# A change to a kernel

A Trainium2 kernel in raw Bass. Each change is traced through the code before it is run; then its result is given, and at the end why.

## The inputs

From the reference program:

~~~python
D_MODEL = 1024
BATCH = 1
SEQ = 512
DEPTH = 2
CTX_LEN = 256
GRID_W = 64
MIX_WIDTH = D_MODEL
RET_HEADS = 4
RET_WIDTH = MIX_WIDTH // 4
RET_DV = RET_WIDTH // RET_HEADS
RET_DK = RET_DV // 2
GLA_HEADS = 4
GLA_WIDTH = MIX_WIDTH // 4
GLA_DV = GLA_WIDTH // GLA_HEADS
GLA_DK = GLA_DV // 2
GLA_RANK = 16
GLA_TAU = 16.0
GQA_WIDTH = MIX_WIDTH - RET_WIDTH - GLA_WIDTH
GQA_HEAD_DIM = 64
GQA_HEADS = GQA_WIDTH // GQA_HEAD_DIM
GQA_KV_HEADS = 2
GQA_GROUP = GQA_HEADS // GQA_KV_HEADS
D_FF = 4 * D_MODEL
SCAN_CHUNK = 64
Q_BLOCK = 128
ROPE_BASE = 10000.0
NORM_EPS = 1e-6
IN_SPLIT_SIZES = (RET_HEADS * RET_DK, RET_HEADS * RET_DK, RET_WIDTH, RET_WIDTH,
                  GLA_HEADS * GLA_DK, GLA_HEADS * GLA_DK, GLA_WIDTH, GLA_WIDTH, 2 * GLA_RANK,
                  GQA_WIDTH, GQA_KV_HEADS * GQA_HEAD_DIM, GQA_KV_HEADS * GQA_HEAD_DIM)
IN_WIDTH = sum(IN_SPLIT_SIZES)
kernel_name = 'hybrid_ret_gla_gqa_prefix_dit_block'
_drawn_inputs = setup_inputs
def setup_inputs(seed: int = 0) -> dict:
    key = jax.random.key(seed)
    ks = jax.random.split(key, 20)
    nrm = lambda k, shape, s: jax.random.normal(k, shape, jnp.float32) * s
    ret_logit0 = jnp.asarray(np.log(2.0 ** (5.0 + np.arange(RET_HEADS)) - 1.0), dtype=jnp.float32)
    return {
        'x': nrm(ks[0], (BATCH, SEQ, D_MODEL), 1.0),
        'c': nrm(ks[1], (BATCH, D_MODEL), 1.0),
        'ctx': nrm(ks[2], (BATCH, CTX_LEN, D_MODEL), 1.0),
        'c_ctx': nrm(ks[3], (D_MODEL,), 1.0),
        'mod_w': nrm(ks[4], (DEPTH, D_MODEL, 6 * D_MODEL), 0.5 * D_MODEL ** -0.5),
        'mod_b': nrm(ks[5], (DEPTH, 6 * D_MODEL), 0.01),
        'attn_norm_g': 1.0 + nrm(ks[6], (DEPTH, D_MODEL), 0.05),
        'mlp_norm_g': 1.0 + nrm(ks[7], (DEPTH, D_MODEL), 0.05),
        'w_in': nrm(ks[8], (DEPTH, D_MODEL, IN_WIDTH), D_MODEL ** -0.5),
        'w_out': nrm(ks[9], (DEPTH, MIX_WIDTH, D_MODEL), MIX_WIDTH ** -0.5),
        'ret_decay_logit': ret_logit0 + nrm(ks[10], (DEPTH, 2, RET_HEADS), 0.01),
        'gla_gate_w': nrm(ks[11], (DEPTH, 2, GLA_RANK, GLA_HEADS * GLA_DK), GLA_RANK ** -0.5),
        'gla_gate_b': nrm(ks[12], (DEPTH, 2, GLA_HEADS * GLA_DK), 0.1),
        'qk_norm_g': 1.0 + nrm(ks[13], (DEPTH, 2, GQA_HEAD_DIM), 0.05),
        'mlp_w1': nrm(ks[14], (DEPTH, D_MODEL, D_FF), D_MODEL ** -0.5),
        'mlp_w2': nrm(ks[15], (DEPTH, D_FF, D_MODEL), D_FF ** -0.5),
        'final_norm_g': 1.0 + nrm(ks[16], (D_MODEL,), 0.05),
    }
def setup_inputs(seed=0):
    import zlib
    import numpy as np
    out = dict(_drawn_inputs(seed))
    spreads = {}
    factors = {'attn_norm_g': 2.922, 'gla_gate_b': 8.0, 'qk_norm_g': 8.0}
    for name, (base, spread) in spreads.items():
        noise = np.random.default_rng([zlib.crc32(name.encode()), seed]).standard_normal(out[name].shape)
        drawn = base * np.exp(spread * noise) if base else spread * noise
        out[name] = __import__('jax').numpy.asarray(drawn.astype(out[name].dtype))
    for name, factor in factors.items():
        out[name] = (out[name] * factor).astype(out[name].dtype)
    return out
~~~

## The kernel

This version passes the check below. Parts that the changes do not touch are left out, as marked.

~~~python
from contextlib import ExitStack
import concourse.bass as bass
from concourse import mybir
F32 = mybir.dt.float32
F32R = mybir.dt.float32r
ALU = mybir.AluOpType
ACT = mybir.ActivationFunctionType
AX = mybir.AxisListType
P = 128
D = 1024
KT = D // P
CTX, LAT = 256, 512
T = CTX + LAT
TT = T // P
DEPTH = 2
# ... lines 16 to 18 left out
NFG = FF // D
EPS = 1e-6
RING = 4
SLAB = 256
# ... lines 23 to 29 left out
W_IN_SLABS = [(256, 256), (0, 256), (512, 256), (1024, 256), (1536, 32), (768, 256), (1280, 256),
              (2080, 256), (1568, 256), (1824, 256)]
(RET_V, RET_QK, RET_G, GLA_V, GLA_LOW, GLA_QK, GLA_G, ATT_KV, ATT_Q01, ATT_Q23) = range(10)
N_MOD = 6 * D // P
SH_A, SC_A, GT_A, SH_M, SC_M, GT_M = (KT * i for i in range(6))
COLS_C = 0
COLS_FG = 16
COLS_L = 24
L_MODB, L_AG, L_MG, L_QG, L_KG, L_GB, L_RD, L_N = 0, 48, 56, 64, 65, 66, 68, 70
def layer_program():
    win = [("w", "in", s) for s in range(len(W_IN_SLABS))]
    phases = {}
    phases["start"] = [("pm"[n % 2], 0, n) for n in range(8)]
    rest = [("m", 0, n) for n in range(8, 24)]
    mixed = []
    for s, slab in enumerate(win):
        mixed.append(slab)
        take = 2 if s < 6 else 1
        mixed += rest[:take]
        rest = rest[take:]
    assert not rest
# ... lines 51 to 59 stand in the diff
    return phases
# ... lines 61 to 90 stand in the diff
    repeats = {p: NFG if p.startswith("mlp") else 1 for p in order}
    first_slab, first_w, first_m = {}, {}, {}
    ns = nw = nm = 0
    is_mod = lambda s: s[0] != "w"
    for p in order:
        first_slab[p], first_w[p], first_m[p] = ns, nw, nm
        ns += repeats[p] * len(phases[p])
        nw += repeats[p] * sum(s[0] == "w" for s in phases[p])
        nm += repeats[p] * sum(is_mod(s) for s in phases[p])
    flat = [s[0] for p in order for _ in range(repeats[p]) for s in phases[p]]
    ctx = ExitStack()
    with ctx:
        def sb(name, shape, dt=F32, stack=ctx):
            return stack.enter_context(nc.sbuf_tensor(name, shape, dt))
        sems = {}
        def sem(name):
            if name not in sems:
                sems[name] = ctx.enter_context(nc.semaphore(name))
            return sems[name]
        xT = sb("xT", [P, KT, T])
        raw = sb("raw", [P, RING, KT, SLAB])
        w_hi = sb("w_hi", [P, 2, KT, P], F32R)
        w_lo = sb("w_lo", [P, 2, KT, P], F32R)
        rope = sb("rope", [P, 4, LAT])
        squares = sb("squares", [P, 5, P])
        cols = sb("cols", [P, COLS_L + DEPTH * L_N])
        gate_w = sb("gate_w", [32, DEPTH, 2, P])
        modv = sb("modv", [P, DEPTH, N_MOD, 2])
# ... lines 119 to 126 stand in the diff
            nsq = sb("nsq", [P, 2, T], F32, own)
            nacc = sb("nacc", [P, T], F32, own)
            nrs = sb("nrs", [P, T], F32, own)
        s_diag = sb("s_diag", [P, 2, NCH, 2 * DV])
        mask_f, mask_b, ident, ones, blocks = (squares[:, i, :] for i in range(5))
        with ExitStack() as own:
            g2 = sb("g2", [P, 2, T], F32, own)
            bcum = sb("bcum", [P, 2, T], F32, own)
            q_dec = sb("q_dec", [P, 2, T], F32, own)
            k_dec = sb("k_dec", [P, 2, T], F32, own)
            k2T = sb("k2T", [P, 2, TT, P], F32, own)
            state = sb("state", [P, 2, NCH, DV], F32, own)
            probs = sb("probs", [P, 2, 2, P], F32, own)
# ... lines 140 to 175 left out
        raw_ready = [sem(f"raw_ready{i}") for i in range(RING)]
        cols_ready, consts_ready, x_ready = sem("cols_ready"), sem("consts_ready"), sem("x_ready")
        w_hi_ready, w_lo_ready = sem("w_hi_ready"), sem("w_lo_ready")
        unit_done, unit_evacuated = sem("unit_done"), sem("unit_evacuated")
        mod_done, mod_evacuated = sem("mod_done"), sem("mod_evacuated")
        mod_acc_ready, mod_acc_step = sem("mod_acc_ready"), sem("mod_acc_step")
# ... lines 182 to 193 left out
        def phase_w(phase):
            return sum(s[0] == "w" for s in phases[phase])
        def at(phase, j, i):
            n = first_slab[phase] + j
            per = len(phases[phase])
            kinds = [s[0] for s in phases[phase]]
            assert repeats[phase] == 1 or per % RING == 0
            per_w = kinds.count("w")
            w = first_w[phase] + kinds[:j].count("w") + i * per_w
            m = first_m[phase] + j - kinds[:j].count("w") + i * (per - per_w)
            return n % RING, 16 * (n // RING + 1) + 16 * (per // RING) * i, 2 * w, m
        units_before_norm = {1: 2 * first_w["mlp0"], 2: 2 * first_w["in1"], 3: 2 * first_w["mlp1"],
# ... lines 206 to 210 left out
                return [(CTX, LAT, 0)]
            return [(0, 512, 0), (512, 256, 512)]
        CTX_UNITS = {(RET_V, 0), (RET_V, 1), (RET_QK, 1), (GLA_V, 0), (GLA_V, 1), (GLA_QK, 1), (GLA_LOW, 0), (ATT_KV, 0),
                     (ATT_KV, 1)}
        value_place = [4, 5, 6, 7, 7]
        turned = [ret_v[:, :, 0:P], ret_v[:, :, P:2 * P], gla_v[:, :, 0:P], gla_v[:, :, P:2 * P], att_v[:]]
        work = {p: work_items(phases[p]) for p in order}
        OUT_BANK, MAX_BANK = 6 * 512, 7 * 512
        def score_place(n):
            return psum[:, 3 * 512 * (n % 2):3 * 512 * (n % 2 + 1)]
        def attention_items(layer):
            return [(h, b, CTX // P if b == 0 else TT) for h in range(HQ) for b in range(layer, T // QB)]
        def before(layer, name):
# ... lines 224 to 231 stand in the diff
                split(phase, later[0][1], i, later[0][2])
            elif repeats[phase] > 1 and not (isinstance(i, int) and i == repeats[phase] - 1):
                split(phase, 0, i + 1, 0)
            elif order.index(phase) + 1 < len(order):
                split(order[order.index(phase) + 1], 0, 0, 0)
        def place_states(copy, h, dr):
            rows = slice(32 * h, 32 * h + 32)
            return copy(s_diag[rows, dr, :, DV * (h % 2):DV * (h % 2) + DV], state[rows, dr])
        def value_unit(layer, n):
            p = f"in{layer}"
            j = phases[p].index(("w", "in", (RET_V, RET_V, GLA_V, GLA_V, ATT_KV)[n]))
            return at(p, j, 0)[2] + (0, 1, 0, 1, 1)[n]
        def mod_number(phase, j):
            return j - [s[0] for s in phases[phase]][:j].count("w")
        block = ctx.enter_context(nc.Block())
        @block.sync
        def _(sp):
            sp.dma_start(cols[:], d["cols"]).then_inc(cols_ready, 16)
            sp.dma_start(squares[:], d["squares"]).then_inc(cols_ready, 16)
            def load(phase, j, i):
                item = phases[phase][j]
# ... lines 253 to 270 stand in the diff
                    src = d["mod_w"][item[1], item[2] + (4 * i if phase == "mlp0" else 0)]
                elif item[1] == "in":
                    c0, wd = W_IN_SLABS[item[2]]
                    dst, src = dst[:, 0:KT * wd], d["w_in"][layer, :, KT * c0:KT * (c0 + wd)]
                elif item[1] == "out":
# ... lines 276 to 282 stand in the diff
                    sp.compute_val(src.offset * 4)
                if n >= RING:
                    for sm, value in waits:
                        sp.wait_ge(sm, value)
# ... lines 287 to 293 stand in the diff
                    for j in range(len(phases[p])):
                        load(p, j, 0)
                        if p == "start" and j == 3:
                            sp.dma_start(xT[:], d["xT"]).then_inc(x_ready, 16)
                            sp.dma_start(gate_w[:], d["gate_w"]).then_inc(consts_ready, 16)
                            sp.dma_start(rope[:], d["rope"]).then_inc(consts_ready, 16)
            for k in range(KT):
                sp.wait_ge(sem("out_ready"), k + 1)
                sp.dma_start(d["out"][:, k, :], nout[:, k % 2, :]).then_inc(sem(f"out_stored{k % 2}"), 16)
            sp.wait_ge(sem("out_stored0"), 16 * KT // 2)
            sp.wait_ge(sem("out_stored1"), 16 * KT // 2)
        @block.tensor
        def _(pe):
            mm = nc.tensor.matmul
            def mod_slab(phase, j, i):
                slot, ready, _, m = at(phase, j, i)
                kind = phases[phase][j][0]
                if phase == "start" and j == 0:
                    pe.wait_ge(sem("silu_c_ready"), 1)
                if kind == "p":
                    pe.wait_ge(raw_ready[slot], ready)
                if phase != "start" or j >= 2:
# ... lines 316 to 326 stand in the diff
                    o = pair[3][:, 512 * par + 2 * t:512 * par + 2 * t + 2]
                    for k in range(KT):
                        last = mm(o, raw[:, slot, k, t * P:(t + 1) * P], silu_c[:, k, :], start=(k == 0), stop=(k == KT - 1))
                last.then_inc(mod_done, 1)
            def unit(phase, j, i, half, first):
                item = phases[phase][j]
                layer = int(phase[-1])
                _, _, u, _ = at(phase, j, i)
                u = u + half
                pe.wait_ge(w_lo_ready, u + 1)
                if not (phase == "in0" and j == 0):
                    pe.wait_ge(unit_evacuated, u - 1)
                par = half
                out = pair[par]
                a_hi, a_lo = (u_hi, u_lo) if item[1] == "2" else (h_hi, h_lo)
                m = 32 if units_of(item) == 1 else P
                for k in range(KT):
                    if first:
                        if item[1] == "2":
                            pe.wait_ge(u_lo_ready, (KT * NFG * layer + k + 1) + KT * i)
                        else:
                            nh = KT * h_count[phase] + k + 1
                            pe.wait_ge(h_lo_ready, nh)
                    for n, (w, a) in enumerate(((w_hi, a_hi), (w_hi, a_lo), (w_lo, a_hi))):
                        for t0, width, c0 in spans(layer, item, half):
                            last = mm(out[0:m, c0:c0 + width], w[:, par, k, 0:m], a[:, k, t0:t0 + width],
                                      start=(k == 0 and n == 0), stop=(k == KT - 1 and n == 2))
                last.then_inc(unit_done, 2 if units_of(item) == 1 else 1)
            h_count = {"in0": 0, "out0": 1, "mlp0": 2, "in1": 3, "out1": 4, "mlp1": 5}
            def turn_values(layer, n):
                u_made = value_unit(layer, n)
                pe.wait_ge(unit_evacuated, u_made + 1)
                if n or layer:
                    pe.wait_ge(sem("values_copied"), 5 * layer + n)
                for t in range(TT):
                    last = nc.tensor.transpose(pair[2][:, t * P:(t + 1) * P], y[:, value_place[n], t * P:(t + 1) * P], ident)
                last.then_inc(sem("values_turned"), 1)
            def products(phase, i=0):
                for kind, j, *half in work[phase]:
                    if kind == "t":
# ... lines 367 to 373 stand in the diff
                for t0, width in cuts(CTX if n >= 3 else 0):
                    last = mm(pair[2][:, t0:t0 + width], ones, nacc[:, t0:t0 + width], start=True, stop=True)
                last.then_inc(sem("norm_sum_ready"), 1)
            def scans(layer, ty):
                S = lambda name: sem(f"{name}_{layer}_{ty}")
                v = (ret_v, gla_v)[ty]
                first = 0 if layer == 0 else CTX // P
                if ty == 1:
                    pe.wait_ge(unit_evacuated, 2 * first_w[f"in{layer}"] + 20)
                    for dr in range(2):
                        if dr == 0:
                            pe.wait_ge(sem(f"y_done_{layer}_0"), 1)
# ... lines 386 to 416 left out
                def outputs(r):
# ... lines 418 to 426 left out
                    for c in (2 * t, 2 * t + 1):
                        for dr in range(2):
                            if c == (0, CTX // CH - 1)[dr]:
                                continue
# ... lines 431 to 451 left out
            def attention(layer):
# ... lines 453 to 462 left out
                items = attention_items(layer)
                def scores(n):
                    h, b, tiles = items[n]
# ... lines 466 to 470 left out
                    for k in range(tiles):
                        for m, kk in enumerate((kk_hi, kk_lo)):
# ... lines 473 to 484 left out
                def subtract_max(n):
                    pe.wait_ge(S("neg_diag_ready"), before(layer, "neg_diag_ready") + n + 1)
                    for k in range(items[n][2]):
# ... lines 488 to 490 left out
                def weigh(n, part):
                    h, b, tiles = items[n]
# ... lines 493 to 507 left out
                for n in range(len(items) + 2):
                    if n < len(items):
# ... lines 510 to 512 left out
                    if n + 1 < len(items):
# ... lines 514 to 516 left out
                    if n < len(items):
# ... lines 518 to 522 left out
            for layer in range(DEPTH):
                products(f"in{layer}")
                pe.wait_ge(unit_evacuated, 2 * first_w[f"in{layer}"] + 20)
                if layer == 0:
                    pe.wait_ge(mod_evacuated, first_m["out0"])
                scans(layer, 0)
                scans(layer, 1)
                attention(layer)
                products(f"out{layer}")
                norm_sum(2 * layer + 1)
                with pe.Fori(0, NFG - 1) as i:
                    products(f"mlp{layer}", i)
                products(f"mlp{layer}", NFG - 1)
                norm_sum(2 * layer + 2)
        @block.scalar
        def _(act):
            F = nc.scalar.activation
            def split_hi(phase, j, i, half):
                item = phases[phase][j]
                slot, ready, u, _ = at(phase, j, i)
                u = u + half
                act.wait_ge(raw_ready[slot], ready)
                if not (phase == "in0" and j == 0):
                    act.wait_ge(unit_done, u - 1)
                if units_of(item) == 1:
                    src = raw[:, slot].rearrange("p k c -> p (k c)")[:, 0:KT * 32].rearrange("p (k c) -> p k c", k=KT)
                    F(w_hi[:, 0, :, 0:32], src, ACT.Copy).then_inc(w_hi_ready, 2)
                else:
                    F(w_hi[:, half], raw[:, slot, :, half * P:(half + 1) * P], ACT.Copy).then_inc(w_hi_ready, 1)
            def run(phase, i=0):
                t_from = 0 if phase.endswith("0") else CTX
                layer = int(phase[-1]) if phase != "start" else 0
                for n, (kind, j, *half) in enumerate(work[phase]):
                    if kind == "t":
                        act.wait_ge(sem("values_turned"), 5 * layer + j + 1)
                        F(turned[j], pair[2][:, 0:T].rearrange("p (t c) -> p t c", t=TT), ACT.Copy).then_inc(
                            sem("values_copied"), 1)
                        continue
                    if kind != "u":
                        continue
                    half = half[0]
                    split_next(split_hi, phase, n, i)
                    item = phases[phase][j]
                    if item[1] == "1":
                        m = 2 * item[2] + half
                        cnt = (KT * NFG * layer + m + 1) + KT * i
                        _, _, u, _ = at(phase, j, i)
# ... lines 570 to 638 left out
            def attention(layer):
# ... lines 640 to 657 left out
                items = attention_items(layer)
                per = len(items) // 4
                def split_q(p):
                    act.wait_ge(S("q_ready"), before(layer, "q_ready") + p + 1)
                    if p >= 2:
                        act.wait_ge(S("att_scores_ready"), before(layer, "att_scores_ready") + per * (p - 1))
# ... lines 664 to 669 left out
                for n in range(len(items) + 2):
# ... lines 671 to 675 left out
                    if n < len(items):
                        act.wait_ge(S("shifted"), before(layer, "shifted") + n + 1)
                        width = QB * items[n][2]
# ... lines 679 to 683 left out
                    if n % per == 1 and n // per + 1 < HQ // 2:
                        split_q(n // per + 1)
            def root(S, layer, n, t_from):
                act.wait_ge(S("qsum_ready"), before(layer, "qsum_ready") + n + 1)
                if n >= 2:
                    act.wait_ge(S("qrs_used"), before(layer, "qrs_used") + n - 1)
                act_link(F(qrs[:, n % 2, t_from:], pair[n % 2][:, t_from:T], ACT.Ln, bias=EPS))
                F(qrs[:, n % 2, t_from:], qrs[:, n % 2, t_from:], ACT.Exp, scale=-0.5).then_inc(S("qrs_ready"), 1)
            def split_y(layer):
                t_from = 0 if layer == 0 else CTX
                act.wait_ge(sem("y_att_ready"), before(layer, "y_att_ready") + len(attention_items(layer)))
                for k in range(KT):
                    F(h_hi[:, k, t_from:], y[:, k, t_from:], ACT.Copy).then_inc(h_hi_ready, 1)
            nc.scalar.preload_act_table_set("natural_log_exp_and_others")
            act.wait_ge(cols_ready, 32)
            F(ones_r[:], ones, ACT.Copy).then_inc(sem("ones_r_ready"), 1)
            act.wait_ge(sem("ln_first"), 1)
            act_link(F(lgam[:, :, :], small[:, 0:4].rearrange("p (l d) -> p l d", l=2), ACT.Exp))
            F(lgam[:, :, :], lgam[:, :, :], ACT.Ln, bias=1.0).then_inc(sem("lgam_softplus"), 1)
            F(silu_c[:], cols[:, 0:16].rearrange("p (k s) -> p k s", s=2), ACT.Exp, scale=-1.0).then_inc(sem("exp_c_ready"), 1)
            split_hi("in0", 0, 0, 0)
            norm(0, False)
            for layer in range(DEPTH):
                run(f"in{layer}")
                scans(layer, 0)
                scans(layer, 1)
                attention(layer)
                split_y(layer)
                run(f"out{layer}")
                norm(2 * layer + 1, layer == 1)
                with act.Fori(0, NFG - 1) as i:
                    run(f"mlp{layer}", i)
                run(f"mlp{layer}", NFG - 1)
                norm(2 * layer + 2, layer == 1, final=(layer == 1))
        @block.vector
        def _(dve):
            V = nc.vector
            shuffles = {w: [(p // (2 * w)) * 2 * w + (p % (2 * w) + w) % (2 * w) for p in range(32)] for w in (8, 16)}
            def split_lo(phase, j, i, half):
                item = phases[phase][j]
                slot, ready, u, _ = at(phase, j, i)
                u = u + half
                dve.wait_ge(raw_ready[slot], ready)
                if units_of(item) == 1:
                    dve.wait_ge(w_hi_ready, u + 2)
                    src = raw[:, slot].rearrange("p k c -> p (k c)")[:, 0:KT * 32].rearrange("p (k c) -> p k c", k=KT)
                    V.tensor_tensor(w_lo[:, 0, :, 0:32], src, w_hi[:, 0, :, 0:32].bitcast(F32),
                                    ALU.subtract).then_inc(w_lo_ready, 2)
                else:
                    dve.wait_ge(w_hi_ready, u + 1)
                    V.tensor_tensor(w_lo[:, half], raw[:, slot, :, half * P:(half + 1) * P], w_hi[:, half].bitcast(F32),
                                    ALU.subtract).then_inc(w_lo_ready, 1)
            def in_target(s, half):
                if s == ATT_KV:
# ... lines 738 to 740 left out
                return y[:, {RET_V: 4, GLA_V: 6, RET_G: 0, GLA_G: 2, ATT_Q01: 4, ATT_Q23: 6}[s] + half]
            def evacuate(phase, j, i, half):
                item = phases[phase][j]
                layer = int(phase[-1])
                _, _, u, _ = at(phase, j, i)
                u = u + half
                ps = pair[half]
                sp = spans(layer, item, half)
                lat = len(sp) == 1
                if item[1] == "in":
                    if units_of(item) == 1:
# ... lines 752 to 756 left out
                    if item[2] in (ATT_KV, ATT_Q01, ATT_Q23):
                        turned_by_now = {ATT_KV: 4, ATT_Q01: 4, ATT_Q23: 5}[item[2]]
# ... lines 759 to 769 left out
                    dve.wait_ge(relu_ready, cnt)
                    full = u_full[:, half, t_from:]
                    V.tensor_tensor(full, full, ps[:, 0:T - t_from], ALU.mult).then_inc(unit_evacuated, 1)
                    dve.wait_ge(u_hi_ready, cnt)
                    V.tensor_tensor(u_lo[:, m, t_from:], full, u_hi[:, m, t_from:].bitcast(F32),
                                    ALU.subtract).then_inc(u_lo_ready, 1)
                    return
                gt = (GT_A if item[1] == "out" else GT_M) + m
                for t0, t1, s in ([] if lat else [(0, CTX, 1)]) + [(CTX, T, 0)]:
                    c0 = t0 - t_from
                    last = V.scalar_tensor_tensor(out=xT[:, m, t0:t1], in0=ps[:, c0:c0 + t1 - t0],
                                                  scalar=modv[:, layer, gt, s:s + 1], in1=xT[:, m, t0:t1],
                                                  op0=ALU.mult, op1=ALU.add)
# ... lines 783 to 801 stand in the diff
                            ins.then_inc(mod_acc_step, 1)
                ins.then_inc(mod_acc_ready, 1)
            def evacuate_mod(phase, j, i):
                item = phases[phase][j]
                _, _, _, m = at(phase, j, i)
                par = (first_m[phase] + mod_number(phase, j)) % 2
                dve.wait_ge(mod_done, m + 1)
                l = item[1]
                ps = pair[3][:, 512 * par:512 * par + 4].rearrange("p (t s) -> p t s", s=2)
                base = COLS_L + L_N * l + L_MODB
                n = item[2] + (4 * i if phase == "mlp0" else 0)
                if phase == "mlp0":
                    out = modv[:, l].rearrange("p (n t) s -> p n (t s)", t=2)[:, bass.ds(n, 1), :].rearrange("p n (t s) -> p (n t) s", s=2)
                    bias = cols[:, base:base + N_MOD].rearrange("p (n t) -> p n t", t=2)[:, bass.ds(n, 1), :]
                    bias = bias.rearrange("p n (t s) -> p (n t) s", s=1)
                else:
                    out = modv[:, l, 2 * n:2 * n + 2, :]
                    bias = cols[:, base + 2 * n:base + 2 * n + 2].rearrange("p (t s) -> p t s", s=1)
                V.tensor_tensor(out, ps, bias.to_broadcast([P, 2, 2]), ALU.add).then_inc(mod_evacuated, 1)
# ... lines 821 to 842 stand in the diff
                t_from = CTX if lat_only else 0
                rows = slice(t_from, T)
                l, sc = n // 2, (SC_A, SC_M)[n % 2]
                if not final:
                    g = cols[:, COLS_L + L_N * l + (L_AG, L_MG)[n % 2]:][:, 0:KT].rearrange("p (k s) -> p k s", s=1)
                    dve.wait_ge(mod_evacuated, {0: 8, 1: 24, 2: 48, 3: 48}[n])
                    dve_link(V.scalar_tensor_tensor(out=gain[:], in0=modv[:, l, sc:sc + KT, :], scalar=1.0,
                                                    in1=g.to_broadcast([P, KT, 2]), op0=ALU.add, op1=ALU.mult))
                for k in range(1, KT):
                    dve.wait_ge(sem("norm_sq_ready"), KT * n + k + 1)
                    a = nsq[:, 0, rows] if k == 1 else nacc[:, rows]
                    ins = V.tensor_tensor(nacc[:, rows], a, nsq[:, k % 2, rows], ALU.add)
                    ins.then_inc(sem("norm_sq_used"), 2 if k == 1 else 1)
                    dve.wait_ge(sem("norm_sq_used"), KT * n + k + 1)
                dve.wait_ge(sem("norm_rs_ready"), n + 1)
                for k in range(KT):
                    if final:
# ... lines 860 to 864 left out
                        continue
# ... lines 866 to 886 left out
            def rotate(x, table, width, done=None):
# ... lines 888 to 892 left out
                if done is None:
# ... lines 894 to 984 left out
            def attention(layer):
# ... lines 986 to 1005 left out
                items = attention_items(layer)
                per = len(items) // 4
# ... lines 1008 to 1014 left out
                def largest(n):
                    dve.wait_ge(S("att_scores_ready"), before(layer, "att_scores_ready") + n + 1)
                    width = QB * items[n][2]
                    V.tensor_reduce(mx[:, n % 2], score_place(n)[:, 0:width].rearrange("p (k q) -> p q k", q=QB), AX.X,
                                    ALU.max).then_inc(S("mx_ready"), 1)
                def negate_max(n):
                    dve.wait_ge(S("mx_turned"), before(layer, "mx_turned") + n + 1)
                    top = small[:, 2 * (n % 2):2 * (n % 2) + 2]
# ... lines 1023 to 1030 left out
                def take_out(n):
                    h, b, _ = items[n]
# ... lines 1033 to 1040 left out
                for n in range(len(items) + 2):
                    if n < len(items):
                        negate_max(n)
                    if n + 1 < len(items):
# ... lines 1045 to 1047 left out
                    if n % per == 1 and n // per + 1 < HQ // 2:
                        split_q(n // per + 1)
                dve.wait_ge(S("y_att_ready"), before(layer, "y_att_ready") + len(items))
# ... lines 1051 to 1056 left out
            V.memset(small[:], 0.0).then_inc(sem("small_clear"), 1)
            dve.wait_ge(sem("small_clear"), 1)
            dve.wait_ge(cols_ready, 32)
            for l in range(DEPTH):
                rd = COLS_L + L_N * l + L_RD
                last = V.scalar_tensor_tensor(out=small[:, 2 * l:2 * l + 2], in0=cols[:, rd:rd + 2], scalar=-1.0,
                                              in1=cols[:, rd:rd + 2], op0=ALU.mult, op1=ALU.min)
            last.then_inc(sem("ln_first"), 1)
            dve.wait_ge(sem("exp_c_ready"), 1)
            dve_link(V.tensor_scalar(silu_c[:], silu_c[:], 1.0, None, ALU.add))
            dve_link(V.reciprocal(silu_c[:], silu_c[:]))
            V.tensor_tensor(silu_c[:], silu_c[:], cols[:, 0:16].rearrange("p (k s) -> p k s", s=2),
                            ALU.mult).then_inc(sem("silu_c_ready"), 1)
            dve.wait_ge(sem("lgam_softplus"), 1)
            for l in range(DEPTH):
                rd = COLS_L + L_N * l + L_RD
                dve_link(V.scalar_tensor_tensor(out=lgam[:, l, :], in0=cols[:, rd:rd + 2], scalar=0.0, in1=lgam[:, l, :],
                                                op0=ALU.min, op1=ALU.subtract))
            run("start")
            split_lo("in0", 0, 0, 0)
            norm(0, False)
            dve.wait_ge(consts_ready, 32)
            for layer in range(DEPTH):
                run(f"in{layer}")
                dve.wait_ge(unit_evacuated, 2 * first_w[f"in{layer}"] + 20)
                scans(layer, 0)
                scans(layer, 1)
                attention(layer)
                split_y(layer)
                dve.wait_ge(mod_evacuated, (24, 48)[layer])
                run(f"out{layer}")
                norm(2 * layer + 1, layer == 1)
                with dve.Fori(0, NFG - 1) as i:
                    run(f"mlp{layer}", i)
                run(f"mlp{layer}", NFG - 1)
                norm(2 * layer + 2, layer == 1, final=(layer == 1))
# ... lines 1093 to 1108 left out
def kernel(**inputs):
# ... lines 1110 to 1113 left out
    a = {k: np.asarray(v) for k, v in inputs.items()}
# ... lines 1115 to 1117 left out
    def slabs(w, groups):
        lead, cols = w.shape[:-2], w.shape[-1]
        w = w.reshape(lead + (groups, KT, P, cols // SLAB, SLAB))
        n = len(lead)
        w = w.transpose(tuple(range(n + 1)) + (n + 3, n + 2, n + 1, n + 4))
        return np.ascontiguousarray(w).reshape(lead + (groups, cols // SLAB, P, KT * SLAB))
    arrays = {}
    arrays["xT"] = tiles(np.concatenate([a["ctx"][0], a["x"][0]], axis=0).T)
    arrays["mod_w"] = slabs(a["mod_w"], 1)[:, 0]
    arrays["w_out"] = slabs(a["w_out"], 1)[:, 0]
    w1 = a["mlp_w1"].reshape(DEPTH, D, NFG, D).transpose(0, 2, 1, 3)
    arrays["w_1"] = slabs(w1, 1)[:, :, 0].reshape(DEPTH * NFG, 4, P, KT * SLAB)
    arrays["w_2"] = slabs(a["mlp_w2"], NFG).reshape(DEPTH * NFG, 4, P, KT * SLAB)
# ... lines 1131 to 1157 left out
    arrays["squares"] = np.ascontiguousarray(np.stack(
        [same & (j <= i), same & (j > i), i == j, np.ones((P, P)), (i // 64 == j // 64) / 64.0], axis=1).astype(f))
    nc = bacc.Bacc("TRN2", target_bir_lowering=False, num_devices=1)
    drams = {k: nc.dram_tensor(f"in_{k}", v.shape, mybir.dt.float32, kind="ExternalInput").ap() for k, v in arrays.items()}
    drams["out"] = nc.dram_tensor("out", (P, KT, LAT), mybir.dt.float32, kind="ExternalOutput").ap()
    build(nc, drams)
    r = run(nc, [{f"in_{k}": v for k, v in arrays.items()}], core_ids=[0])
    return r.results[0]["out"].transpose(2, 1, 0).reshape(1, LAT, D)
~~~

## The check

Each version is built for the chip and then run in the instruction-level simulator with its race detector on. The run must end, and the outputs must be finite and agree with the reference within bounds. A version can fail by a data race, a semaphore race, a deadlock, NaN or inf, wrong values, a read of memory that it has not written, or a refusal by the build. The simulator fills memory that was never written with NaN and refuses most reads of bytes that still belong to an earlier tile.

## Change 1, to the kernel above

~~~diff
--- before.py
+++ after.py
@@ -51,9 +51,12 @@
     phases["in0"] = mixed
     m = [("m", 1, n) for n in range(8)]
     w = [("w", "out", s) for s in range(4)]
-    phases["out0"] = [w[0], m[0], m[1], w[1], m[2], m[3], m[4], m[5], m[6], w[2], w[3], m[7]]
-    phases["mlp0"] = [("w", "1", 0), ("w", "1", 1), ("m", 1, 8), ("w", "1", 2), ("w", "1", 3), ("m", 1, 9),
-                      ("w", "2", 0), ("w", "2", 1), ("m", 1, 10), ("w", "2", 2), ("w", "2", 3), ("m", 1, 11)]
+    phases["out0"] = [m[0], m[1], w[0], m[2], m[3], w[1], m[4], m[5], w[2], m[6], m[7], w[3]]
+    phases["mlp0"] = []
+    for matrix in "12":
+        w1 = [("w", matrix, s) for s in range(4)]
+        m1 = [("m", 1, 8 + 2 * (matrix == "2") + s) for s in range(2)]
+        phases["mlp0"] += [w1[0], m1[0], w1[1], w1[2], m1[1], w1[3]]
     phases["in1"] = win
     phases["out1"] = w
     phases["mlp1"] = [("w", "1", s) for s in range(4)] + [("w", "2", s) for s in range(4)]
@@ -61,30 +64,30 @@
 def units_of(item):
     return 1 if item[1:] == ("in", GLA_LOW) else 2
 def work_items(slabs):
-    out, waiting, values = [], [], []
+    out, seen, summed, values = [], [], [], []
     made = 0
     for j, item in enumerate(slabs):
-        if item[0] != "w":
-            waiting.append((item[0], j))
-            if j + 1 < len(slabs) and slabs[j + 1][0] != "w":
-                continue
-            at = [n for n, o in enumerate(out) if o[0] == "u"]
-            halves = [n for n in at if out[n][1] == out[at[-1]][1]] if at else []
-            if len(halves) == 2 and len(waiting) > 1:
-                out[halves[0] + 1:halves[0] + 1] = waiting[:len(waiting) // 2]
-                out += waiting[len(waiting) // 2:]
-            else:
-                out += waiting
-            waiting = []
-            continue
-        for half in range(units_of(item)):
-            out.append(("u", j, half))
-            if values:
-                out.append(("t", values.pop()))
-            if item[1] == "in" and (item[2] in (RET_V, GLA_V) or (item[2], half) == (ATT_KV, 1)):
-                values.append(made)
-                made += 1
-    return out
+        if item[0] == "p":
+            out += [("s", j + 1), ("p", j), ("m", j + 1)]
+        elif item[0] == "m":
+            if not (j and slabs[j - 1][0] == "p"):
+                seen.append(j)
+        else:
+            for half in range(units_of(item)):
+                out.append(("u", j, half))
+                if values:
+                    out.append(("t", values.pop()))
+                if item[1] == "in" and (item[2] in (RET_V, GLA_V) or (item[2], half) == (ATT_KV, 1)):
+                    values.append(made)
+                    made += 1
+                out += [("m", summed.pop())] if summed else []
+                if seen:
+                    summed.append(seen.pop(0))
+                    out.append(("s", summed[0]))
+    for j in seen:
+        out += [("m", k) for k in summed] + [("s", j)]
+        summed = [j]
+    return out + [("m", k) for k in summed]
 def build(nc, d):
     phases = layer_program()
     order = ["start", "in0", "out0", "mlp0", "in1", "out1", "mlp1"]
@@ -119,8 +122,8 @@
         silu_c = sb("silu_c", [P, KT, 2])
         gain = sb("gain", [P, KT, 2])
         lgam = sb("lgam", [P, DEPTH, 2])
-        small = sb("small", [P, 64])
-        mod_acc = sb("mod_acc", [P, 2, SLAB])
+        small = sb("small", [P, 4])
+        mod_acc = sb("mod_acc", [P, 2, 2, SLAB])
         ones_r = sb("ones_r", [P, P], F32R)
         decs = sb("decs", [P, 2, NCH])
         with ExitStack() as own:
@@ -224,8 +227,8 @@
             per_layer = {"qsq_ready": 5, "qsum_ready": 5, "qrs_ready": 5, "qrs_used": 5, "q_ready": 4, "qq_hi_ready": 4,
                          "qq_lo_ready": 4, "k_ready": 1, "kk_hi_ready": 1, "kk_lo_ready": 1, "v_ones_ready": 1}
             return layer * per_layer.get(name, len(attention_items(0)))
-        def m_by_dve(m, phase, j, i):
-            return m - 4 if phase != "start" else j // 2
+        def ahead(kind, phase, j, i):
+            return flat[:first_slab[phase] + j].count(kind) + i * [s[0] for s in phases[phase]].count(kind)
         def split_next(split, phase, n, i):
             later = [o for o in work[phase][n + 1:] if o[0] == "u"]
             if later:
@@ -253,18 +256,15 @@
                 slot, _, _, _ = at(phase, j, i)
                 n = first_slab[phase] + j
                 if n >= RING:
-                    before = flat[:n - RING + 1]
-                    per = len(phases[phase])
-                    step = {kind: 0 for kind in "wmp"}
-                    if repeats[phase] > 1:
-                        for r in range(1, repeats[phase]):
-                            now, nxt = flat[:n + (r - 1) * per - RING + 1], flat[:n + r * per - RING + 1]
-                            found = {kind: nxt.count(kind) - now.count(kind) for kind in "wmp"}
-                            assert r == 1 or found == step, "the slab pattern changes into the loop"
-                            step = found
-                    waits = [(sm, each * before.count(kind) - less + each * step[kind] * i)
+                    used = lambda kind, r: flat[:n + r * len(phases[phase]) - RING + 1].count(kind)
+                    if isinstance(i, int):
+                        before, step = {kind: used(kind, i) for kind in "wmp"}, {kind: 0 for kind in "wmp"}
+                    else:
+                        step = {kind: used(kind, 2) - used(kind, 1) for kind in "wmp"}
+                        before = {kind: used(kind, 1) - step[kind] for kind in "wmp"}
+                    waits = [(sm, each * before[kind] - less + each * step[kind] * i)
                              for sm, each, less, kind in ((mod_done, 2, 1, "p"), (mod_acc_ready, 1, 0, "m"),
-                                                          (w_lo_ready, 2, 0, "w")) if before.count(kind)]
+                                                          (w_lo_ready, 2, 0, "w")) if before[kind]]
                 layer = int(phase[-1]) if phase != "start" else 0
                 dst = raw[:, slot].rearrange("p k c -> p (k c)")
                 if item[0] != "w":
@@ -276,7 +276,7 @@
                     src = d["w_out"][layer, item[2]]
                 else:
                     src = d["w_" + item[1]][layer * NFG + i, item[2]]
-                if repeats[phase] > 1:
+                if not isinstance(i, int):
                     for _, value in waits:
                         if not isinstance(value, int):
                             sp.compute_val(value)
@@ -287,7 +287,9 @@
                 sp.dma_start(dst, src).then_inc(raw_ready[slot], 16)
             for p in order:
                 if repeats[p] > 1:
-                    with sp.Fori(0, repeats[p]) as i:
+                    for j in range(len(phases[p])):
+                        load(p, j, 0)
+                    with sp.Fori(1, repeats[p]) as i:
                         for j in range(len(phases[p])):
                             load(p, j, i)
                 else:
@@ -316,11 +318,12 @@
                     pe.wait_ge(mod_evacuated, m - 1)
                 par = (first_m[phase] + mod_number(phase, j)) % 2
                 if kind == "m":
-                    pe.wait_ge(mod_acc_ready, m_by_dve(m, phase, j, i) + 1)
+                    pe.wait_ge(mod_acc_ready, ahead("m", phase, j, i) + 1)
+                    acc = mod_acc[:, ahead("m", phase, j, 0) % 2]
                     for t in range(2):
                         for s in range(2):
                             last = mm(pair[3][:, 512 * par + 2 * t + s:512 * par + 2 * t + s + 1],
-                                      mod_acc[:, s, t * P:(t + 1) * P], ones[:, 0:1], start=True, stop=True)
+                                      acc[:, s, t * P:(t + 1) * P], ones[:, 0:1], start=True, stop=True)
                     last.then_inc(mod_done, 1)
                     return
                 for t in range(2):
@@ -367,7 +370,7 @@
                         turn_values(int(phase[-1]), j)
                     elif kind == "u":
                         unit(phase, j, i, half[0], half[0] == 0 and phases[phase][j][2] == 0)
-                    else:
+                    elif kind != "s":
                         mod_slab(phase, j, i)
             def norm_sum(n):
                 pe.wait_ge(sem("norm_sq_used"), KT * (n + 1))
@@ -783,19 +786,24 @@
                 last.then_inc(unit_evacuated, 1)
             def sum_mod(phase, j, i):
                 slot, ready, _, m = at(phase, j, i)
-                dm = m_by_dve(m, phase, j, i)
-                if phase == "start" and j == 1:
-                    dve.wait_ge(sem("silu_c_ready"), 1)
+                n = ahead("m", phase, j, i)
+                if repeats[phase] > 1:
+                    dve.wait_ge(mod_done, m - 1)
                 else:
-                    dve.wait_ge(mod_done, m)
+                    mods = [k for k in flat if k != "w"]
+                    earlier = [x for x in range(m) if mods[x] == "m"]
+                    if len(earlier) >= 2:
+                        dve.wait_ge(mod_done, earlier[-2] + 1)
+                    elif not earlier:
+                        dve.wait_ge(sem("silu_c_ready"), 1)
                 dve.wait_ge(raw_ready[slot], ready)
                 for k in range(KT):
                     for s in range(2):
-                        a = mod_acc[:, s, :]
+                        a = mod_acc[:, ahead("m", phase, j, 0) % 2, s, :]
                         if k == 0:
                             ins = V.tensor_scalar(a, raw[:, slot, k, :], silu_c[:, k, s:s + 1], None, ALU.mult)
                         else:
-                            dve.wait_ge(mod_acc_step, 2 * (KT - 1) * dm + 2 * (k - 1) + s + 1)
+                            dve.wait_ge(mod_acc_step, 2 * (KT - 1) * n + 2 * (k - 1) + s + 1)
                             ins = V.scalar_tensor_tensor(out=a, in0=raw[:, slot, k, :], scalar=silu_c[:, k, s:s + 1],
                                                          in1=a, op0=ALU.mult, op1=ALU.add)
                         if k < KT - 1:
@@ -821,22 +829,26 @@
             def run(phase, i=0):
                 todo = None
                 items = work[phase]
+                units = False
                 for n, (kind, j, *half) in enumerate(items):
                     if kind == "u":
+                        units = True
                         split_next(split_lo, phase, n, i)
-                        if n + 1 < len(items) and items[n + 1][0] == "m":
-                            if todo is not None:
-                                evacuate_mod(phase, todo, i)
-                            sum_mod(phase, items[n + 1][1], i)
-                            todo = items[n + 1][1]
+                        if todo is not None:
+                            evacuate_mod(phase, todo, i)
+                            todo = None
+                        for later in items[n + 1:]:
+                            if later[0] == "u":
+                                break
+                            if later[0] == "s":
+                                sum_mod(phase, later[1], i)
                         evacuate(phase, j, i, half[0])
+                    elif kind == "s" and not units:
+                        sum_mod(phase, j, i)
                     elif kind in "mp":
-                        if todo != j:
-                            if todo is not None:
-                                evacuate_mod(phase, todo, i)
-                            if kind == "m":
-                                sum_mod(phase, j, i)
-                            todo = j
+                        if todo is not None:
+                            evacuate_mod(phase, todo, i)
+                        todo = j
                 if todo is not None:
                     evacuate_mod(phase, todo, i)
             def norm(n, lat_only, final=False):
~~~

### Trace

1. The diff, in its order.
   - `layer_program`: new orders for `out0` and `mlp0`; `in0` (`mixed`) is untouched.
   - `work_items`: separate `("s", j)` items for summing and `("m", j)` items for the matmul.
   - `small` goes from [P,64] to [P,4]; `mod_acc` gains a dimension of two.
   - `m_by_dve` becomes `ahead`, a count of one kind of slab.
   - `load`: waits on `mod_done`, `mod_acc_ready` and `w_lo_ready` are recomputed, and the loop on SP is peeled by one trip.
   - `mod_slab`: reads half `ahead % 2` of `mod_acc` into `pair[3]`. `products` skips `"s"`.
   - `sum_mod`: new `mod_done` waits, a buffer index, and `mod_acc_step` values counted by `n`.
   - DVE `run`: a new order of split, `evacuate_mod`, `sum_mod` and `evacuate`.

2. SBUF. `small` loses 60 floats, 240 bytes a partition; `mod_acc` gains 512 floats, 2048 bytes. The net is +1808 bytes. The total cannot be formed from the printed lines. Printed uses of `small` are `small[:]`, `small[:, 0:4]`, `2 * l:2 * l + 2` and `2 * (n % 2):2 * (n % 2) + 2`, all within four columns. Uses in left-out lines cannot be judged. The operands of `V.tensor_scalar` and of the matmul are still two-dimensional slices of the same dtype, so nothing changes in legality.

3. Phase `start` is p,m,p,m,... with eight slabs. `work_items` gives s1 p0 m1 s3 p2 m3 s5 p4 m5 s7 p6 m7. DVE runs sum 1, evacuate 0, sum 3, evacuate 1, evacuate 2, sum 5, and so on.
   - Can PE stall here? For p2, `mod_evacuated, m - 1` is 1, and evacuation 0 precedes sum 3. For m3 it is 2, met by evacuation 1, which follows sum 3. For p4 it is 3, and evacuation 2 comes before sum 5. No cycle.
   - Is `mod_acc` overwritten early? Sums 1, 3, 5 and 7 use halves 0, 1, 0, 1. Sum 5 has `earlier` = [1, 3] and waits `mod_done` >= 2, which is the matmul of slab 1 that read half 0. Sum 3 uses a fresh half. Sum 1 waits `silu_c_ready`. Closed by `dve.wait_ge(mod_done, earlier[-2] + 1)`.
   - Steps of the chain: for n = 1 the first wait is 14 + 0 + 0 + 1 = 15. Sum 0 gives 14 increments and the first k = 0 operation of sum 1 gives the fifteenth. The numbering holds.
   - The last `todo` is evacuated at the end, so `mod_evacuated` reaches 8 for `norm(0)`.

4. Loads in `start`. Slab 4 waits `mod_done` >= 1 (one "p" freed). Slab 5 also waits `mod_acc_ready` >= 1. Slab 7 waits `mod_done` >= 3 and `mod_acc_ready` >= 2. Sum 7 is issued on DVE after evacuation 4, by when both counts are reachable. Phase `start` completes.

5. The order of `in0`. The loop appends a weight slab, then its mod slabs: j = 0 w, 1 m, 2 m, 3 w, 4 m, 5 m, 6 w, and so on. `first_slab["in0"]` is 8. In `work_items`, slab 0 finds `seen` empty, giving u(0,0), u(0,1) and a turn item. Then `seen` is [1, 2]. Slab 3 gives u(3,0), a turn item, s1, then u(3,1), m1, s2. So s2 stands after u(3,1).

6. Does that lag fit a ring of four? Slab j = 6 has n = 14, and `n % RING` is slot 2. Its predecessor in slot 2 is n = 10, which is j = 2. `load` is called with i = 0, an int, so `used` counts in `flat[:11]`: four "p", four "m" of `start`, then j = 0 (w), 1 (m), 2 (m). That gives six "m". SP therefore waits `mod_acc_ready` >= 6 before loading slab 6. The sixth increment is the end of the sum of j = 2, since start gives four, j = 1 the fifth and j = 2 the sixth.

7. Does DVE reach the sum of j = 2 without slab 6? The branch for a unit first runs `split_next(split_lo, phase, n, i)`, then evacuates `todo`, and only then loops `for later in items[n + 1:]` to call `sum_mod`.
   - u(0,0): splits u(0,1). u(0,1): splits u(3,0), for which slab 3 (n = 11) needs only `flat[:8]` freed. Both pass.
   - u(3,0): splits u(3,1), sums j = 1 (`mod_acc_ready` becomes 5), evacuates.
   - u(3,1): the first later unit is u(6,0), so `split_lo` is called for j = 6. It executes `dve.wait_ge(raw_ready[slot], ready)` with slot 2 and ready = 16*(14 // 4 + 1) = 64. Slot 2 is loaded by n = 2, 6, 10 and 14, so 64 needs n = 14.

8. Can anything break the circle? SP sits at n = 14 waiting `mod_acc_ready` >= 6, and it issues its loads in one stream. DVE sits at `raw_ready[2]` >= 64, and the sum that would bring `mod_acc_ready` to 6 is later in DVE's own program. The Trainium skill states that the VectorE queue is strict FIFO, so the sum cannot pass the wait. `mod_acc_ready` has no other printed incrementer than `ins.then_inc(mod_acc_ready, 1)` in `sum_mod`. ScalarE's `split_hi` for j = 6 waits on the same `raw_ready`. PE can add nothing to `mod_acc_ready`. The circle is closed on every schedule.

9. Is the circle an artefact of the `before` rewrite? The former expression also counted `flat[:n - RING + 1]`, so it also demanded six. In the former `work_items`, with `waiting` = [1, 2] after slab 0, items were u(0,0), m1, u(0,1), m2. Both sums thus came before the split of u(6,0). The new lag of one weight slab is what moves the sum of j = 2 behind it.

10. The remaining places, briefly. `out0` now reads m, m, w, m, m, w: u(2,0), s0, u(2,1), m0, s1. At u(2,1) the split of slab 5 needs slab 1 freed, and s1 comes after the split: the same circle, met later. In `mlp0` each group is w, m, w, w, m, w, and the sum of j = 1 sits in u(2,0)'s iteration, whose split needs only slab 2, already loaded; it is never reached. The loop wait `mod_done, m - 1` leaves the two halves of `mod_acc` protected.

11. Weighing. No fault precedes `in0`: the buffer halves, step counts and PSUM parities of `start` close. In `in0`, at unit (3,1), DVE waits for slab 6, SP waits for the sum of slab 2, and that sum stands behind DVE's wait. This is certain on every schedule, and no wrong data is needed to reach it. The forecast is a deadlock.

Verdict before the run: it deadlocks (chance of passing: 3 in 100).

### Result

The version deadlocked.

~~~text
DeadlockException: Deadlock detected!
simulate(): machine quiescent with 13 timeline(s) still parked — deadlock:
  Core 0: DVE waits for SP, SP waits for DVE.
  The program has branches, so an instruction said to be still to come may never run.
  Core 0: DVE is stuck at I-10031 (EventSemaphore, just before kernel.py:737): raw_ready2 (Sem102) is 48 and must be >= 64. SP I-95 (DMACopy, kernel.py:287) would add 16, but comes 1 instruction after I-94, where SP is stuck; 21 more instructions would add to it.
  Core 0: SP is stuck at I-94 (EventSemaphore, just before kernel.py:287): mod_acc_ready (Sem113) is 5 and must be >= 6. DVE I-10064 (TensorScalarPtr, kernel.py:807) would add 1, but comes 18 instructio
~~~

## Trying a fix

Steps 7 and 8 found it: `raw_ready2`, 48 of 64 on DVE, and `mod_acc_ready`, 5 of 6 on SP; the message is cut. Repair: sum before `split_next`, which also cures `out0`. `GLA_LOW`, slab 12, has one unit, so with two mod slabs behind it only one mod slab may directly precede it.

~~~diff
--- before.py
+++ after.py
@@ -45,5 +45,5 @@
     for s, slab in enumerate(win):
         mixed.append(slab)
-        take = 2 if s < 6 else 1
+        take = 2 if s < 7 and s != 3 else 1
         mixed += rest[:take]
         rest = rest[take:]
@@ -834,5 +834,4 @@
                     if kind == "u":
                         units = True
-                        split_next(split_lo, phase, n, i)
                         if todo is not None:
                             evacuate_mod(phase, todo, i)
@@ -843,4 +842,5 @@
                             if later[0] == "s":
                                 sum_mod(phase, later[1], i)
+                        split_next(split_lo, phase, n, i)
                         evacuate(phase, j, i, half[0])
                     elif kind == "s" and not units:
~~~

At every last unit of a weight slab, the sums now free all slabs up to four before the next one; the new counts still give 16 mod slabs and satisfy the assert. Besides its own slab's load, each sum needs only matmuls two sums back, which need no later split. The `mlp0` loop closes too. The risks are left-out waits and a race that the deadlock hid; they are smaller than the evidence for passing. Chance of passing: 82 in 100.

The patched version gave wrong values.

~~~text
output 0 (1, 512, 1024): relative error 4.641e-01 (under 2e-2 is asked for); farthest at (0, 414, 94): -3.2707273960113525 for 4.827480316162109
~~~

### A second try, on top of the first

The first fault is gone: the run ends. The message, output 0 with relative error 4.641e-01, shows a second fault that the deadlock hid. `split_next`, used by ScalarE and VectorE, crosses a phase with `split(order[order.index(phase) + 1], 0, 0, 0)`, so it takes slab 0 as the next weight slab. Change 1 made slab 0 of `out0` the mod slab `m[0]`; `w[0]` is slab 2. At the last unit of `in0`, `at` gives slab 0 and slab 2 the same weight number, so every wait and count fits, but `w_hi` and `w_lo` half 0 hold mod weights. PE multiplies them as the first half of `w[0]`. The crossing must find the first weight slab. Mending it there serves both engines and keeps the new order; the other crossings already land on weight slabs.

~~~diff
--- before.py
+++ after.py
@@ -237,5 +237,6 @@
                 split(phase, 0, i + 1, 0)
             elif order.index(phase) + 1 < len(order):
-                split(order[order.index(phase) + 1], 0, 0, 0)
+                following = order[order.index(phase) + 1]
+                split(following, [s[0] for s in phases[following]].index("w"), 0, 0)
         def place_states(copy, h, dr):
             rows = slice(32 * h, 32 * h + 32)
~~~

Both engines now split slab 2 of `out0`, under unchanged unit numbers. The new risk is a longer wait: its slot was last held by slab 24 of `in0`, a weight slab whose second half is split one unit earlier. Slabs 0 and 1 need slabs 22 and 23, also consumed by then, so no circle forms. Left-out lines, such as any use of the narrower `small`, remain a risk, but the wrong values are explained without them. Chance of passing: 90 in 100.

The patched version passed the check.

The version passes: the circles of `in0` and `out0` are open, and `split_next` takes slab 2 of `out0`; it was not run on a chip. The patch cures both faults. It gives up the split ahead of the sums and moves one mod slab from behind slab 9 to behind `GLA_G`. No run tested the `take` line alone. The loop crossing `split(phase, 0, i + 1, 0)` still assumes that slab 0 holds weights; today it does.

## Why change 1 failed

A ring slot must be freed before the freeing engine first waits for its next load, or for any load that SP issues after that one. SP's count and VectorE's program order set this rule. The original kernel also split first, but its items u(0,0), m1, u(0,1), a turn, m2 put both sums ahead of u(3,0).

The one-unit slab tightens the rule. Behind u(12,0) only the sum of slab 10 fits, while the split of slab 15 needs slab 11 summed. Moving the split behind the sums would not have been enough by itself.

The second rule: a lookahead across phases must land on the kind of slab it wants. Before the change slab 0 of `out0` was `w[0]`, so the index 0 was right.

A chip would hang on the first fault: these are real semaphore waits, and the Trainium skill gives VectorE a strict FIFO queue. On the second it would multiply the wrong weights, since no wait tells the slabs apart. No chip run shows either.

The trace in hindsight. Steps 6 to 8 decided it: SP's count of six, DVE's need for 64 in slot 2, and the sum behind the split. They hold.

Step 10 says that `out0` has the same circle. No run reached it unrepaired; recounted, slab 5 (n = 39) needs j = 1 (n = 35), summed after that split. The patched version sums it first.

The trace missed the circle at the one-unit slab 12, and the second fault, which the first try's run showed as wrong values: `split_next` took slab 0 of `out0` for weights. Step 2 left the unseen uses of `small` open; the patched version passes with four columns.

To carry over. When work that frees a ring slot is moved later in one engine's program, check for each slab, n against n - RING, that the freeing work precedes that engine's first wait for the new load or for any load issued after it, and check slabs with fewer units on their own. When a phase's slab order changes, also check calls that assume its slab 0 is a weight slab.
